# A change to a kernel

A Trainium2 kernel in raw Bass. Each change is traced through the code before it is run; then its result is given, and at the end why.

## The inputs

From the reference program:

~~~python
D_MODEL = 1024
BATCH = 1
SEQ = 512
DEPTH = 1
N_META = 16
EPS = 1e-6
DA_HEADS = 4
DA_HEAD_DIM = 64
DA_V_DIM = 2 * DA_HEAD_DIM
DA_WIDTH = DA_HEADS * DA_V_DIM
ROPE_THETA = 500000.0
ROPE_DIM = DA_HEAD_DIM // 4
Q_BLOCK = 128
GLA_HEADS = 4
GLA_DK = 64
GLA_DV = 128
GLA_WIDTH = GLA_HEADS * GLA_DV
GLA_GATE_RANK = 16
GLA_TAU = 16.0
GLA_CHUNK = 64
MIX_WIDTH = DA_WIDTH + GLA_WIDTH
IN_SIZES = (DA_HEADS * 2 * DA_HEAD_DIM, DA_HEADS * 2 * DA_HEAD_DIM, DA_WIDTH, GLA_HEADS * GLA_DK, GLA_HEADS * GLA_DK, GLA_WIDTH, GLA_WIDTH, GLA_GATE_RANK, GLA_GATE_RANK)
IN_WIDTH = sum(IN_SIZES)
PEER_HEADS = 8
PEER_NKEYS = 128
PEER_EXPERTS = PEER_NKEYS * PEER_NKEYS
PEER_KEY_DIM = 128
PEER_TOPK = 16
PEER_BLOCK = 256
POOL_WINDOWS = (2, 4, 8, 16)
N_POOL_GROUPS = 4
D_POOL = D_MODEL // 2
POOL_GROUP = D_POOL // N_POOL_GROUPS
N_HEADS = 8
D_LAT = D_MODEL // 8
N_IDX_HEADS = 8
D_IDX = 32
INDEX_SCALE = (N_IDX_HEADS ** -0.5) * (D_IDX ** -0.5)
ATTN_SCALE = D_LAT ** -0.5
def setup_inputs(seed=0):
    out = dict(first_inputs(seed))
    for name, value in second_inputs(seed + 1).items():
        if name != "x":
            out[name + "_2"] = value
    return out
def setup_inputs(seed=0):
    import zlib
    import numpy as np
    out = dict(_drawn_inputs(seed))
    spreads = {}
    factors = {'gla_norm_w': 2.697, 'b_gate_2': 8.0, 'kv_norm_g_2': 3.579}
    for name, (base, spread) in spreads.items():
        noise = np.random.default_rng([zlib.crc32(name.encode()), seed]).standard_normal(out[name].shape)
        drawn = base * np.exp(spread * noise) if base else spread * noise
        out[name] = jnp.asarray(drawn.astype(out[name].dtype))
    for name, factor in factors.items():
        out[name] = (out[name] * factor).astype(out[name].dtype)
    return out
~~~

## The kernel

This version passes the check below. Parts that the changes do not touch are left out, as marked.

~~~python
import collections
import itertools
import math
from contextlib import ExitStack
import numpy as np
import concourse.bass as bass
from concourse import mybir
F32 = mybir.dt.float32
F32R = mybir.dt.float32r
BF16 = mybir.dt.bfloat16
U32 = mybir.dt.uint32
ALU = mybir.AluOpType
ACT = mybir.ActivationFunctionType
AX = mybir.AxisListType
P = 128
# ... lines 16 to 18 left out
NT = T // P
META = 16
TM = META + T
# ... lines 22 to 29 left out
DA_HEADS, DA_DIM, DA_V = 4, 64, 128
# ... lines 31 to 36 left out
CONSTS = {}
def _const_layout():
    at = 0
    for name, width in (("ident", P), ("causal", P), ("causal_fill", P), ("iota", P), ("sum_f", P + 2),
# ... lines 41 to 47 left out
def const_table():
# ... lines 49 to 57 left out
    put("ident", np.eye(P, dtype=np.float32))
# ... lines 59 to 79 left out
class Chain:
# ... lines 81 to 90 left out
    def end_loop(self, turns):
        assert self.n - self.start == self.per_turn, (self.n - self.start, self.per_turn)
        self.n = self.start + self.per_turn * turns
        self.turn = None
SEMAPHORES = []
class Scope:
# ... lines 97 to 100 left out
    def sem(self, name):
        sem = self.nc.alloc_semaphore(f"{self.name}_{name}")
# ... lines 103 to 106 left out
class WeightRing:
# ... lines 108 to 127 left out
    def round_hi(self, act, n, slot, turn, width=BANK, rows=SLAB):
        act.wait_ge(self.landed[slot], (turn + 1) * 16)
        act.wait_ge(self.slot_free, n + 1)
        act.activation(self.hi[:, slot, :rows, :width], self.raw[:, slot, :rows, :width], ACT.Copy)\
# ... lines 132 to 148 left out
class Gemm:
    def __init__(self, s, ring, bank, name="", banks=NBANK):
        self.ring, self.bank, self.banks = ring, bank, banks
        self.tile_done, self.bank_free = s.sem(name + "tile_done"), s.sem(name + "bank_free")
        self.slab0, self.tile0 = ring.next, 0
    def plan(self, blocks, turns=1):
# ... lines 155 to 164 left out
        if turns > 1:
# ... lines 166 to 169 left out
        self.slab0 += turns * per[0]
        self.tile0 += turns * per[1]
# ... lines 172 to 225 left out
    def take(self, eng, b, use, turn=0):
# ... lines 227 to 256 left out
    def on_vector(self, dve, chain, use, front=None):
# ... lines 258 to 272 left out
class NormColumns:
    def __init__(self, s, rows, meta, gain_col, hi, lo, ident, bank, xs=None, junk=None,
# ... lines 275 to 278 left out
        self.meta, self.gain, self.hi, self.lo, self.ident, self.bank = meta, gain_col, hi, lo, ident, bank
# ... lines 280 to 288 left out
    def on_scalar(self, act, ready, between=None, after_1=None):
# ... lines 290 to 294 left out
        for k in range(KD):
            act.wait_ge(self.turned, k + 1)
            act.activation(self.hi[:, k, self.cols], self.bank[:, (k + self.turn) % NBANK, :], ACT.Copy,
# ... lines 298 to 330 left out
    def on_tensor(self, pe):
        def turn_token(t, k):
            last = pe.transpose(self.bank[:, (k + self.turn) % NBANK, t * P:(t + 1) * P],
                                self.xs[:, t, k * P:(k + 1) * P], self.ident)
            if t == NT - 1:
                last.then_inc(self.turned, 1)
        def turn_meta(b):
            for k in range(KD):
                last = pe.transpose(self.bank[:, b, k * META:(k + 1) * META],
                                    self.xs[0:META, NT, k * P:(k + 1) * P], self.ident[0:META, 0:META])
# ... lines 341 to 356 left out
def phase_project_1(nc, bank, const, io, life):
    with ExitStack() as ctx:
# ... lines 359 to 379 left out
        S = {n: s.sem(n) for n in names}
        lam_in, lam_prod, lam_sum, lam = (L[n] for n in ("lam_in", "lam_prod", "lam_sum", "lam"))
        ident = const[:, CONSTS["ident"][0]:CONSTS["ident"][1]]
        with ExitStack() as first:
            f = Scope(nc, first, "pn")
            h, junk = f.sb("h", [P, NT + 1, D]), f.sb("junk", [P, D])
            norm = NormColumns(f, h[:, 0:NT, :], h[0:META, NT, :], gain, xh, xl, ident, bank, xs=h, junk=junk,
# ... lines 387 to 455 left out
        def _(act):
# ... lines 457 to 475 left out
            for g in range(4):
                act.wait_ge(S["b_done"], g + 1)
                at_end = CHUNK - 1 if g < 2 else 0
                act.activation(ends[:, g, :], bank[:, SIDE + 1 + g % 2, :]
                               .rearrange("p (c i) -> p c i", i=CHUNK)[:, :, at_end], ACT.Copy)
# ... lines 481 to 491 left out
            for g in range(4):
                act.wait_ge(S["k_turned"], g + 1)
                act.activation(ksT[g].rearrange("p t c -> p (t c)"), bank[:, SIDE + 1 + g % 2, :], ACT.Copy)\
                    .then_inc(S["k_taken"], 1)
            act.wait_ge(S["k_turned"], 5)
            act.activation(kmT[:, :], bank[0:META, SIDE + 1, 0:GK], ACT.Copy).then_inc(S["k_taken"], 1)
            act.wait_ge(S["decayed"], 1)
            for i in range(4):
                round_to(v_b["slab0"] + i + 2)
                if i == 0:
                    act.wait_ge(S["kv_done"], 1)
                    for m in range(2):
                        last = act.activation(st[:, m, 0, :], bank[:, SIDE, m * GLA_DV:(m + 1) * GLA_DV], ACT.Copy,
                                              scale=decay_m[:, m:m + 1])
                    last.then_inc(S["kv_taken"], 1)
                for n in (2 * i, 2 * i + 1):
                    d, cp, half = chunk_units[n]
                    act.wait_ge(S["kv_done"], n + 2)
                    for j in range(2):
                        for m in range(2):
# ... lines 512 to 515 left out
                            last = act.activation(st[:, g, to, :],
                                                  bank[:, SIDE + (n + 1) % 3, (j * 2 + m) * GLA_DV:(j * 2 + m + 1) * GLA_DV],
                                                  ACT.Copy, scale=decay[:, g, ch:ch + 1])
# ... lines 519 to 525 left out
        def _(pe):
# ... lines 527 to 563 left out
            for g in range(4):
# ... lines 565 to 567 left out
                for t in range(NT):
                    last = pe.transpose(bank[:, SIDE + 1 + g % 2, t * P:(t + 1) * P], ks[:, g, t * P:(t + 1) * P], ident)
# ... lines 570 to 572 left out
            for m in range(2):
                last = pe.transpose(bank[0:META, SIDE + 1, m * P:(m + 1) * P], km[:, m, :], ident)
# ... lines 575 to 750 left out
            dve.sem_inc(S["states"], 1)
            def take_output(u):
                t, hp = u // 2, u % 2
                dve.wait_ge(S["o_done"], u + 1)
                out = L["mix_g"][:, t, :].rearrange("p (m hp v) -> p m hp v", m=2, hp=2)[:, :, hp, :]
                dve.tensor_copy(out, bank[:, SIDE + u % 3, 0:2 * GLA_DV].rearrange("p (m v) -> p m v", m=2))\
                    .then_inc(S["o_taken"], 1)
            for u in range(4):
                take_output(u)
            take(gr_b)
            dve.wait_ge(S["lam_landed"], 16 * 4)
            dve.wait_ge(S["norm_w_landed"], 16)
            for n in range(2):
                chain(dve.tensor_tensor(lam_prod[:, n, :], lam_in[:, 2 * n, :], lam_in[:, 2 * n + 1, :], ALU.mult))
            dve.tensor_reduce(lam_sum[:, :], lam_prod[:, :, :], AX.X, ALU.add).then_inc(S["lam_done"], 1)
            for u in range(4, 8):
                take_output(u)
            dve.wait_ge(S["lam_exp"], 1)
            chain(dve.tensor_tensor(lam[:, 0:1], lam[:, 1:2], lam[:, 0:1], ALU.subtract))
            chain(dve.tensor_scalar(lam[:, 0:1], lam[:, 0:1], -LAM_INIT, None, ALU.add))
def first_slab(i):
    return (i + KD // 2 // SLAB) % (KD // SLAB)
def phase_diff_attention(nc, bank, const, io, life):
    with ExitStack() as ctx:
        s = Scope(nc, ctx, "da")
        q, k, km, v, vm, mix, mix_g, gr = (life[n] for n in ("q", "k", "k_m", "v", "v_m", "mix", "mix_g", "gr"))
        qT = s.sb("qT", [P, DA_HEADS, T])
        kT = s.sb("kT", [P, DA_HEADS, TM])
        norm_w, sq, lam = life["norm_w"], s.sb("sq", [P, NT * GLA_HEADS, GLA_DV]), life["lam"]
        ss, root = s.sb("ss", [P, NT * GLA_HEADS]), s.sb("root", [P, NT * GLA_HEADS])
        p = s.sb("p", [P, 2, 2, TM])
        a = s.sb("a", [P, 2, TM])
        aT = s.sb("aT", [P, 2, T])
        aTm = s.sb("aTm", [META, 2, P])
        nmax, total, inv = s.sb("nmax", [P, 4]), s.sb("total", [P, 4]), s.sb("inv", [P, 4])
        q_ready, k_ready = s.sem("q_ready"), s.sem("k_ready")
        squared, mean, rooted = s.sem("squared"), s.sem("mean"), s.sem("rooted")
        q_turned, k_turned = s.sem("q_turned"), s.sem("k_turned")
        scored, maxed, exped, pair_done = s.sem("scored"), s.sem("maxed"), s.sem("exped"), s.sem("pair_done")
        diffed, a_turned, aT_ready = s.sem("diffed"), s.sem("a_turned"), s.sem("aT_ready")
        o_done, o_taken = s.sem("o_done"), s.sem("o_taken")
        vec, own_squared = s.sem("vector_steps"), s.sem("own_squared")
        ident = const[:, CONSTS["ident"][0]:CONSTS["ident"][1]]
        turns = [(hd, t) for hd in range(DA_HEADS) for t in range(NT)]
        def pair(r, c):
            return 2 * c
        def scores_of(r, c):
            return bank[:, pair(r, c):pair(r, c) + 2, :].rearrange("p b n -> p (b n)")[:, 0:TM]
        O_BANK, M_BANK, W_BANK = 4, 5, 6
        LINEAR_FROM = 4
        block = s.block()
        ring, out_ss = life["ring"], life["out_ss"]
        @block.sync
        def _(sp):
            for n in range(SLOTS):
                ring.load(sp, n, n, weight_slab(io["w_out"], first_slab(n), 0))
        @block.gpsimd
        def _(pool):
            ring.open_raw(pool)
            for n in range(SLOTS - 1):
                ring.take_lo(pool, n, n)
        @block.scalar
        def _(act):
            for hd in range(DA_HEADS):
                act.wait_ge(q_turned, hd + 1)
                act.activation(qT[:, hd, :], bank[:, hd, :], ACT.Copy, scale=DA_DIM ** -0.5).then_inc(q_ready, 1)
            act.activation(sq[:, :, :].rearrange("p (t h) v -> p t h v", t=NT),
                           mix_g[:, :, :].rearrange("p t (h v) -> p t h v", h=GLA_HEADS), ACT.Square)\
                .then_inc(squared, 1)
            for r in range(len(turns) + 5):
                if r >= 5:
                    hd, t = turns[r - 5]
                    act.wait_ge(o_taken, r - 4)
                    act.activation(sq[:, 0, :], mix[:, t, hd * DA_V:(hd + 1) * DA_V], ACT.Square,
                                   accum_out=out_ss[:, t * DA_HEADS + hd:t * DA_HEADS + hd + 1]).then_inc(own_squared, 1)
                    act.wait_ge(own_squared, r - 4)
                if 6 <= r < 6 + SLOTS - 1:
                    ring.round_hi(act, r - 6, r - 6, 0)
                if 3 <= r < len(turns) + 3:
                    e = r - 3
                    act.wait_ge(a_turned, e + 1)
                    if e >= 2:
                        act.wait_ge(o_done, e - 1)
                    act.activation(aTm[:, e % 2, :], bank[0:META, M_BANK, 0:P], ACT.Copy)
                    act.activation(aT[:, e % 2, :], bank[:, W_BANK + e % 2, :], ACT.Copy).then_inc(aT_ready, 1)
                if r == 1:
                    act.wait_ge(mean, 1)
                    act.activation(root[:, :], ss[:, :], ACT.Sqrt).then_inc(rooted, 1)
                if r < len(turns):
                    for c in range(2):
                        u = 2 * r + c
                        act.wait_ge(maxed, u + 1)
                        if r >= 2:
                            act.wait_ge(diffed, r - 1)
                        act.activation(p[:, r % 2, c, :], scores_of(r, c), ACT.Exp,
                                       bias=nmax[:, u % 4:u % 4 + 1], accum_out=total[:, u % 4:u % 4 + 1])\
                            .then_inc(exped, 1)
        @block.tensor
        def _(pe):
            def columns(b, hd, src, turned):
                for t in range(NT):
                    last = pe.transpose(bank[:, b, t * P:(t + 1) * P], src[:, t, hd * P:(hd + 1) * P], ident)
                last.then_inc(turned, 1)
            ring.open_slots(pe)
            for hd in range(DA_HEADS):
                columns(hd, hd, q, q_turned)
                columns(DA_HEADS + hd, hd, k, k_turned)
            pe.wait_ge(q_ready, 1)
            for hd in range(DA_HEADS):
                last = pe.transpose(bank[:, 0, hd * META:(hd + 1) * META], km[:, hd * P:(hd + 1) * P],
                                    ident[0:META, 0:META])
            last.then_inc(k_turned, 1)
            pe.wait_ge(q_ready, DA_HEADS)
            pe.wait_ge(k_ready, DA_HEADS + 1)
            def score(r, c):
                hd, t = turns[r]
                u = 2 * r + c
                if r:
                    pe.wait_ge(exped, u - 1)
                cc = slice(c * DA_DIM, (c + 1) * DA_DIM)
                b = pair(r, c)
                pe.matmul(bank[:, b, :], qT[cc, hd, t * P:(t + 1) * P], kT[cc, hd, 0:BANK],
                          start=True, stop=True)
                pe.matmul(bank[:, b + 1, 0:TM - BANK], qT[cc, hd, t * P:(t + 1) * P],
# ... lines 875 to 886 stand in the diff
                if e:
                    pe.wait_ge(o_taken, e)
                o = bank[:, O_BANK, 0:DA_V]
                pe.matmul(o, aTm[:, e % 2, :], vm[:, hd * DA_V:(hd + 1) * DA_V], start=True, stop=False)
                for kt in range(NT):
                    last = pe.matmul(o, aT[:, e % 2, kt * P:(kt + 1) * P],
                                     v[:, kt, hd * DA_V:(hd + 1) * DA_V], start=False, stop=kt == NT - 1)
                last.then_inc(o_done, 1)
# ... lines 895 to 906 stand in the diff
            for hd in range(DA_HEADS):
                dve.wait_ge(k_turned, hd + 1)
                dve.tensor_copy(kT[:, hd, META:TM], bank[:, DA_HEADS + hd, :]).then_inc(k_ready, 1)
            dve.wait_ge(k_turned, DA_HEADS + 1)
            dve.tensor_copy(kT[:, :, 0:META],
                            bank[:, 0, 0:DA_HEADS * META].rearrange("p (h m) -> p h m", m=META))\
                .then_inc(k_ready, 1)
            def norm_sums():
                dve.wait_ge(squared, 1)
                chain(dve.tensor_reduce(ss[:, :], sq[:, :, :], AX.X, ALU.add))
                dve.tensor_scalar(ss[:, :], ss[:, :], 1.0 / GLA_DV, EPS, ALU.mult, ALU.add).then_inc(mean, 1)
            def weigh_linear(r):
                n, t = r, r // GLA_HEADS
                o = mix_g[:, t, r % GLA_HEADS * GLA_DV:(r % GLA_HEADS + 1) * GLA_DV]
                last = dve.scalar_tensor_tensor(o, o, root[:, n:n + 1], norm_w[:, :], ALU.mult, ALU.mult)
                if r % GLA_HEADS == GLA_HEADS - 1:
                    chain(last)
                    dve.tensor_tensor(mix_g[:, t, :], mix_g[:, t, :], gr[:, t, :], ALU.mult)
            def take_output(e):
                hd, t = turns[e]
                dve.wait_ge(o_done, e + 1)
                dve.tensor_copy(mix[:, t, hd * DA_V:(hd + 1) * DA_V], bank[:, O_BANK, 0:DA_V])\
                    .then_inc(o_taken, 1)
            def maximum(r, c):
                u = 2 * r + c
                dve.wait_ge(scored, u + 1)
                if u >= 4:
                    dve.wait_ge(exped, u - 3)
                dve.tensor_reduce(nmax[:, u % 4:u % 4 + 1], scores_of(r, c), AX.X, ALU.max, negate=True)\
                    .then_inc(maxed, 1)
            for r in range(len(turns) + 4):
                if r >= 4:
                    take_output(r - 4)
                if r < len(turns):
                    maximum(r, 0)
                if 1 <= r <= len(turns):
                    e = r - 1
                    o = 2 * (e % 2)
                    dve.wait_ge(exped, 2 * e + 2)
                    if e >= 2:
                        dve.wait_ge(a_turned, e - 1)
                    chain(dve.reciprocal(inv[:, o:o + 2], total[:, o:o + 2]))
                    dve.tensor_scalar(a[:, e % 2, :], p[:, e % 2, 0, :], inv[:, o:o + 1], None, ALU.mult)
                    chain(dve.tensor_tensor(inv[:, o + 1:o + 2], inv[:, o + 1:o + 2], lam[:, 0:1], ALU.mult))
                    dve.scalar_tensor_tensor(a[:, e % 2, :], p[:, e % 2, 1, :], inv[:, o + 1:o + 2],
                                             a[:, e % 2, :], ALU.mult, ALU.add).then_inc(diffed, 1)
                if r < len(turns):
                    maximum(r, 1)
                if r == 0:
                    norm_sums()
                if r == LINEAR_FROM:
                    dve.wait_ge(rooted, 1)
                    chain(dve.reciprocal(root[:, :], root[:, :]))
                if LINEAR_FROM <= r:
                    weigh_linear(r - LINEAR_FROM)
class TurnColumns:
    def __init__(self, s, source, hi, lo, ident, bank, name="t_"):
        self.source, self.hi, self.lo, self.ident, self.bank = source, hi, lo, ident, bank
        self.turned, self.hi_done, self.done = s.sem(name + "turned"), s.sem(name + "hi"), s.sem(name + "done")
    def on_tensor(self, pe, ks):
        for k in ks:
            for t in range(NT):
                last = pe.transpose(self.bank[:, 4 + k % 4, t * P:(t + 1) * P], self.source(k, t), self.ident)
            last.then_inc(self.turned, 1)
    def on_scalar(self, act, ks):
        for k in ks:
            act.wait_ge(self.turned, k + 1)
            act.activation(self.hi[:, k, :], self.bank[:, 4 + k % 4, :], ACT.Copy).then_inc(self.hi_done, 1)
    def on_vector(self, dve, ks):
        for k in ks:
            dve.wait_ge(self.hi_done, k + 1)
            dve.tensor_tensor(self.lo[:, k, :], self.bank[:, 4 + k % 4, :], self.hi[:, k, :].bitcast(F32), ALU.subtract)\
                .then_inc(self.done, 1)
PEER_H, PEER_KEYS, PEER_K = 8, 128, 16
HP = 2 * PEER_H
def phase_mix_out(nc, bank, const, io, life):
    dead = list(SEMAPHORES)
    SEMAPHORES.clear()
    SEMAPHORES.extend(life["ring_sems"])
    with ExitStack() as ctx:
# ... lines 987 to 998 left out
        ident = const[:, CONSTS["ident"][0]:CONSTS["ident"][1]]
# ... lines 1000 to 1004 left out
        turn = TurnColumns(s, source, xh, xl, ident, bank)
# ... lines 1006 to 1087 left out
def place(nc, name, at, shape, dt=F32):
    with ExitStack() as over:
        if at:
            over.enter_context(nc.sbuf_tensor(f"below_{name}", [P, at], F32))
        return over.enter_context(nc.sbuf_tensor(name, shape, dt))
Programs = collections.namedtuple("Programs", "sync gpsimd scalar tensor vector ahead")
def phase_peer(nc, bank, const, io, life):
    with ExitStack() as ctx:
        s = Scope(nc, ctx, "pe")
        h = life["h"]
        K, B = PEER_K, HP // 4
# ... lines 1099 to 1109 left out
        ident = const[:, CONSTS["ident"][0]:CONSTS["ident"][1]]
# ... lines 1111 to 1123 left out
        with ExitStack() as first:
# ... lines 1125 to 1139 left out
            norm = NormColumns(f, h, None, gain, xh, xl, ident, bank, gain_landed=gain_landed, turn=A_BANK)
# ... lines 1141 to 1153 left out
        S = {n: s.sem(n) for n in names}
# ... lines 1155 to 1295 left out
        def on_scalar(act, ahead):
            def split_hi(i):
# ... lines 1298 to 1300 left out
                act.activation(wh[:, i % RING, :], raw[:, i % RAW, :], ACT.Copy).then_inc(S["w_hi"], 1)
            def take_item(i):
                kind, n = stream[i]
                act.wait_ge(S["item_done"], i + 1)
                if kind == "query":
                    if n >= 2:
                        act.wait_ge(S["scored"], n - 1)
                    act.activation(qT[:, n % 2, :], bank[:, A_BANK + i % 2, :], ACT.Copy).then_inc(S["taken"], 1)
# ... lines 1309 to 1312 left out
            def take_scores(n):
# ... lines 1314 to 1317 left out
                act.activation(sc[:, b % 2, :, :].rearrange("p (t i) k -> p t i k", i=4)[:, :, i, :],
                               bank[:, S_BANK + n % 2, :].rearrange("p (t k) -> p t k", t=NT), ACT.Copy)\
# ... lines 1320 to 1323 left out
            def take_spread(g):
# ... lines 1325 to 1328 left out
                act.activation(slices[:, piece % 2, :, n:n + SPREAD].rearrange("p i n -> p n i"),
                               bank[:, G_BANK + g % 4, :].rearrange("p (n i) -> p n i", n=SPREAD), ACT.Copy)\
                    .then_inc(S["spread_taken"], 1)
            def split_hidden(n):
# ... lines 1333 to 1337 left out
                act.activation(hh[:, n % 4, :], a_in[:, n % 4, :], ACT.Copy).then_inc(S["h_hi"], 1)
# ... lines 1339 to 1355 left out
        def on_tensor(pe):
# ... lines 1357 to 1378 left out
            def turn_picks():
                pe.wait_ge(S["picked"], B)
                pe.wait_ge(S["hot_used"], B)
                for j in range(3):
                    last = pe.transpose(bank[:, G_BANK + j, 0:P], pick[:, NT - 1, j, :], ident)
# ... lines 1384 to 1418 left out
        def on_vector(dve, ahead, own, weigh):
# ... lines 1420 to 1451 left out
            def number_lanes():
                dve.tensor_tensor(cell_f[:, 0, :], ident, iota, ALU.mult)
# ... lines 1454 to 1621 left out
        self.banks, self.before = {}, {}
# ... lines 1623 to 1651 left out
def phase_second(nc, bank, io, life):
    with ExitStack() as ctx:
# ... lines 1654 to 1660 left out
        B = 2 * X
# ... lines 1662 to 1674 left out
        score = over("score", B + 18688, [P, NT, TM])
# ... lines 1676 to 1717 left out
        S = {n: s.sem(n) for n in names}
        w_landed = [s.sem(f"w_landed{k}") for k in range(RAW)]
        taken_by = {"act": S["act_taken"], "dve": S["dve_taken"]}
        ident = const[:, CONSTS["ident"][0]:CONSTS["ident"][1]]
# ... lines 1722 to 1727 left out
        norm_2 = NormColumns(Scope(nc, ctx, "s2b"), h, None, gain_2, fh, fl, ident, bank, xs_2, junk_2,
# ... lines 1729 to 1737 left out
        I_BANK, C_BANK, M_BANK = 4, 6, 7
        SC_BANK, T_BANK, O_BANK, PM_BANK = 4, 6, 7, 3
# ... lines 1740 to 1847 left out
        def split_hi(act, i):
# ... lines 1849 to 1851 left out
            act.activation(wh[:, i % RING, 0:width(i)], raw[:, i % RAW, 0:width(i)], ACT.Copy)\
# ... lines 1853 to 1856 left out
        def on_scalar(act):
            def take(i):
# ... lines 1859 to 1871 left out
                elif kind == "weigh":
                    act.activation(wiT[:, :], got[0:IDX_H, :], ACT.Copy).then_inc(S["act_taken"], 1)
                else:
# ... lines 1875 to 1879 left out
                    if len(banks) == 2:
                        act.activation(dst[:, 0:HM], got[:, 0:HM], ACT.Copy)
                        act.activation(dst[:, HM:TM], bank[:, banks[1], 0:HM], ACT.Copy).then_inc(S["act_taken"], 1)
                    else:
                        act.activation(dst, got, ACT.Copy).then_inc(S["act_taken"], 1)
# ... lines 1885 to 1892 left out
            def attend(n):
                if n >= 4:
# ... lines 1895 to 1897 left out
                    act.activation(oh[:, hd, t * P:(t + 1) * P], bank[:, O_BANK, 0:P], ACT.Copy)\
                        .then_inc(S["o_hi"], 1)
                if 3 <= n <= NP + 2:
# ... lines 1901 to 1905 left out
                    act.activation(pTm[:, e % 2, :], bank[0:META, PM_BANK, 0:P], ACT.Copy)
                    act.activation(pT[:, e % 2, 0:(t + 1) * P], bank[:, T_BANK, 0:(t + 1) * P], ACT.Copy)\
# ... lines 1908 to 1943 left out
            for k in range(2):
                for t in range(2):
                    act.activation(xs[:, t, halves[k]], xg[:, t, halves[k]], ACT.Copy, scale=rstd[:, 1, t:t + 1])\
                        .then_inc(S["scaled_a"], 1)
            for k in range(KD):
                act.wait_ge(S["x_turned"], k + 1)
                act.activation(xh[:, k, tokens], bank[:, k, :], ACT.Copy, scale=gain[:, k:k + 1]).then_inc(S["x_hi"], 1)
            act.wait_ge(S["small_landed"], 16 * 5)
            for i in range(N):
# ... lines 1953 to 1967 left out
                if i == at["q", 4]:
                    act.wait_ge(S["c_back"], 1)
                    act.activation(cT[:, META:TM], bank[:, C_BANK, :], ACT.Copy)
                    act.activation(cT[:, 0:META], bank[:, M_BANK, 0:META], ACT.Copy).then_inc(S["c_ready"], 1)
                if i == MIX_AT:
                    act.wait_ge(S["summed"], len(units))
                    for g in range(POOL_GROUPS):
                        act.wait_ge(S["mixed"], g + 1)
                        act.activation(ph[:, g, :], bank[:, 4 + g, :], ACT.Copy, scale=scale[:, g:g + 1])\
                            .then_inc(S["mixed_hi"], 1)
                if i == at["yb", 0]:
                    act.wait_ge(S["conv_done"], 1)
                    act.wait_ge(S["o_lo"], NP)
                    act.activation(vh[:, :, :], conv, ACT.Copy).then_inc(S["conv_hi"], 1)
                if kind == "yc":
                    for d in (2 * n, 2 * n + 1):
                        act.wait_ge(S["summed_c"], d + 1)
                        act.activation(mh[:, d, :], m_sum[:, d, :], ACT.Copy).then_inc(S["m_hi"], 1)
# ... lines 1986 to 1988 left out
                if kind == "up":
                    act.wait_ge(S["hidden"], n + 1)
                    act.activation(ah[:, n, :], hid[:, n % 2, :], ACT.Copy).then_inc(S["a_hi"], 1)
            last_stats.on_scalar(act, lambda e, t: e.wait_ge(S["h_done"], NT + t + 1))
        def on_tensor(pe):
# ... lines 1994 to 2078 left out
            def attend(n):
# ... lines 2080 to 2096 left out
                if 2 <= n <= NP + 1:
# ... lines 2098 to 2102 left out
                    pe.transpose(bank[0:META, PM_BANK, 0:P], p[:, e % 3, 0:META], ident)
                    for kt in range(t + 1):
                        last = pe.transpose(bank[:, T_BANK, kt * P:(kt + 1) * P],
                                            p[:, e % 3, META + kt * P:META + (kt + 1) * P], ident)
# ... lines 2107 to 2119 left out
            def turn_half(e):
                pe.wait_ge(S["scaled_a"], 2 * (e + 1))
                pe.wait_ge(S["scaled_v"], 2 * (e + 1))
                for k in range(e * PART, (e + 1) * PART):
                    for t in range(NT):
                        last = pe.transpose(bank[:, k, t * P:(t + 1) * P], xs[:, t, k * P:(k + 1) * P], ident)
                    last.then_inc(S["x_turned"], 1)
            turn_half(0)
            for i in range(N):
# ... lines 2129 to 2141 left out
                if i == 0:
                    pe.wait_ge(S["scaled_m"], 1)
                    for k in range(KD):
                        last = pe.transpose(bank[:, I_BANK, k * META:(k + 1) * META],
                                            xs[0:META, NT, k * P:(k + 1) * P], ident[0:META, 0:META])
                    last.then_inc(S["x_turned"], 1)
                if i == at["q", 0]:
                    pe.wait_ge(S["act_taken"], plan.count[at["weigh", 0]])
                    for t in range(NT):
                        pe.transpose(bank[:, C_BANK, t * P:(t + 1) * P], craw[:, META + t * P:META + (t + 1) * P],
                                     ident)
                    pe.transpose(bank[0:META, M_BANK, 0:P], craw[:, 0:META], ident)
                    for t in range(NT):
                        last = pe.transpose(bank[:, M_BANK, P + t * IDX_H:P + (t + 1) * IDX_H],
                                            wiT[:, t * P:(t + 1) * P], ident[0:IDX_H, 0:IDX_H])
                    last.then_inc(S["c_turned"], 1)
                if i == at["q", 3]:
                    pe.wait_ge(S["c_done"], NT + 1)
                    for t in range(NT):
                        pe.transpose(bank[:, C_BANK, t * P:(t + 1) * P], c[:, t, :], ident)
                    pe.transpose(bank[:, M_BANK, 0:META], cm[:, :], ident[0:META, 0:META]).then_inc(S["c_back"], 1)
# ... lines 2163 to 2186 left out
        def on_vector(dve):
            chain = Chain(dve, S["vector_steps"])
            def index_sum(n):
                t, hd = units[n]
                dve.wait_ge(S["relued"], n + 1)
                got, acc = rel[:, n % 2, 0:seen(t)], score[:, t, 0:seen(t)]
# ... lines 2193 to 2198 left out
            def own_scores():
                dve.wait_ge(S["summed"], len(units))
                for t in range(NT):
                    own = score[:, t, META + t * P:seen(t)]
                    last = dve.tensor_tensor(own, own, causal, ALU.mult)
                chain(last)
                for t in range(NT):
                    own = score[:, t, META + t * P:seen(t)]
                    last = dve.tensor_tensor(own, own, causal_fill, ALU.add)
                chain(last)
            def strike_8():
                for t in range(NT):
                    last = dve.max(best[:, t, :], score[:, t, 0:seen(t)])
                chain(last)
                for t in range(NT):
                    work = score[:, t, 0:seen(t)]
                    last = dve.match_replace(work, best[:, t, :], work, NEG)
                chain(last)
            def make_bias():
                for t in range(NT):
                    last = dve.tensor_scalar(bias[:, t, 0:seen(t)], score[:, t, 0:seen(t)], 2 * NEG / 3, 1.0,
# ... lines 2220 to 2334 left out
            for i in range(N):
# ... lines 2336 to 2346 left out
                if i == at["q", 1]:
                    dve.wait_ge(S["c_turned"], 1)
                    dve.tensor_scalar(wi[:, :, :],
                                      bank[:, M_BANK, P:P + NT * IDX_H].rearrange("p (t h) -> p t h", t=NT),
                                      INDEX_SCALE, None, ALU.mult).then_inc(S["wi_ready"], 1)
                    dve.tensor_copy(cm[:, :], bank[0:META, M_BANK, 0:P])
# ... lines 2353 to 2405 left out
        bank = whole.enter_context(nc.psum_tensor("bank", [P, NBANK, BANK], F32))
# ... lines 2407 to 2520 left out
~~~

## The check

Each version is built for the chip and then run in the instruction-level simulator with its race detector on. The run must end, and the outputs must be finite and agree with the reference within bounds. A version can fail by a data race, a semaphore race, a deadlock, NaN or inf, wrong values, a read of memory that it has not written, or a refusal by the build. The simulator fills memory that was never written with NaN and refuses most reads of bytes that still belong to an earlier tile.

## Change 1, to the kernel above

~~~diff
--- before.py
+++ after.py
@@ -875,12 +875,14 @@
                           kT[cc, hd, BANK:TM], start=True, stop=True).then_inc(scored, 1)
             def turn_weights(e):
                 pe.wait_ge(diffed, e + 1)
+                if e >= 2:
+                    pe.wait_ge(aT_ready, e - 1)
+                for kt in range(NT):
+                    pe.transpose(bank[:, W_BANK + e % 2, kt * P:(kt + 1) * P],
+                                 a[:, e % 2, META + kt * P:META + (kt + 1) * P], ident)
+            def turn_meta_weights(e):
                 pe.wait_ge(aT_ready, e)
-                pe.transpose(bank[0:META, M_BANK, 0:P], a[:, e % 2, 0:META], ident)
-                for kt in range(NT):
-                    last = pe.transpose(bank[:, W_BANK + e % 2, kt * P:(kt + 1) * P],
-                                        a[:, e % 2, META + kt * P:META + (kt + 1) * P], ident)
-                last.then_inc(a_turned, 1)
+                pe.transpose(bank[0:META, M_BANK, 0:P], a[:, e % 2, 0:META], ident).then_inc(a_turned, 1)
             def weigh_values(e):
                 hd = turns[e][0]
                 pe.wait_ge(aT_ready, e + 1)
@@ -895,12 +897,14 @@
             for r in range(len(turns) + 3):
                 if r < len(turns):
                     score(r, 0)
-                if r >= 3:
-                    weigh_values(r - 3)
+                if 2 <= r <= len(turns) + 1:
+                    turn_weights(r - 2)
                 if r < len(turns):
                     score(r, 1)
                 if 2 <= r <= len(turns) + 1:
-                    turn_weights(r - 2)
+                    turn_meta_weights(r - 2)
+                if r >= 3:
+                    weigh_values(r - 3)
         @block.vector
         def _(dve):
             chain = Chain(dve, vec)
~~~

### Trace

1. Hunks in order.
 - Hunk 1: `turn_weights(e)` loses `pe.wait_ge(aT_ready, e)` and its `a_turned` increment. It gains `aT_ready >= e-1` for e >= 2, and writes bank `W_BANK + e%2` (6 or 7) from `a[:, e%2, META:]`.
 - Hunk 1, second part: `turn_meta_weights(e)` waits `aT_ready >= e`, writes bank 5 on partitions 0:16 from `a[:, e%2, 0:META]`, and increments `a_turned`.
 - Hunk 2: the tensor order per turn r becomes score(r,0), turn(r-2), score(r,1), meta(r-2), weigh(r-3). Before, it was score(r,0), weigh(r-3), score(r,1), turn(r-2).

2. Is bank 6 or 7 free at the weakened wait? The reader is `act.activation(aT[:, e % 2, :], bank[:, W_BANK + e % 2, :]...).then_inc(aT_ready, 1)`, one increment per e. For e=2 the wait is 1, so copy 0 out of bank 6 has completed. For e=9 it is 8, so copies 0..7 are complete, and copy 7 used bank 7. For e=15 it is 14, so copy 13 is done. Scalar may still read the other bank (copy e-1), which is a different bank and so no collision.

3. The first two turns have no such wait. Banks 6 and 7 earlier held the k columns of heads 2 and 3, read by the vector copies into `kT`. `pe.wait_ge(k_ready, DA_HEADS + 1)` stands before the loop and covers those reads.

4. Bank 5: meta(e) waits `aT_ready >= e`. The `aTm` copy of e-1 precedes the incrementing `aT` copy on the strict FIFO scalar queue, so it has finished reading bank 5. At e=0 the value is 0, and the last reader of bank 5, the k copy for head 1, is behind `k_ready` 5.

5. Does `a_turned` still mean both parts are turned? The increment now hangs on the meta transpose, issued after the four W transposes and after score(r,1). The Trainium skill's TensorE page says matmuls start and complete in program order, transposes being matmuls, so the increment covers banks 6/7 and 5. Scalar reads both only after `a_turned >= e+1`.

6. Source `a[:, e%2, :]`: turn(e) waits `diffed >= e+1`, and meta(e) sits later on the same queue, so it inherits that. Vector overwrites the slot for e+2 only after `a_turned >= e+1` (its line waits e-1 with its own e), now signalled after both reads. That closes the reuse.

7. Slot reuse in `aT` and `aTm`: copy e waits `o_done >= e-1`, so weigh(e-2) is finished. Moving weigh later does not alter the meaning of that count. weigh(e) keeps `aT_ready >= e+1` and `o_taken >= e`, so bank 4 has been drained.

8. Could the later weigh or earlier turn close a cycle? Trip r=2: turn(0) needs diffed 1, from vector turn 1 after maximum(1,0) and exped 2. These need score(1,0) and turn-0 scores only, all issued. meta(0) passes at 0.
 Trip r=3: turn(1) needs diffed 2 from vector turn 2, which needs score(2,0) and exped 4. meta(1) needs aT_ready 1: scalar turn 3 copies e=0 before its exps, with a_turned 1 from trip 2. Its earlier exp(2,1) needs score(2,1) and diffed 1, both available. weigh(0) then passes.

9. Middle trip r=9: turn(7) needs diffed 8 from vector turn 8. That turn takes output 4 (o_done 5, weigh(4) at trip 7) and waits a_turned 6 (meta(5), trip 7). meta(7) needs aT_ready 7 from scalar turn 9: o_taken 5 (weigh(4)), a_turned 7 (trip 8), o_done 5. weigh(6) needs o_taken 6 from vector turn 9, which takes output 5, whose weigh(5) was in trip 8. Every need points to an earlier trip or an earlier part of this one. Scalar's `round_hi` waits concern the ring and do not depend on this order.

10. Last trips: r=16 turns 14 and weighs 13; r=17 turns 15 and weighs 14; r=18 weighs 15. Scalar copy 15 is at its turn 18 and take_output(15) at vector turn 19. Both counts reach 16.

11. Score banks 0..3: score(r,1) still waits `exped >= 2r`, so banks 2,3 are free; score matmuls between the transposes touch other banks. The weigh group in bank 4 remains contiguous, its first matmul with `start=True`, so no flag clearing falls inside it. Operands and shapes are those of the old lines.

12. Weighing: no ordering gap or cycle appears. The riskiest new access is the early write to bank 6/7 while scalar may be one copy behind; `pe.wait_ge(aT_ready, e - 1)` closes it, with `k_ready` for the first two turns. The forecast is a pass.

Verdict before the run: it passes the check (chance of passing: 95 in 100).

### Result

The version passed the check.

## Why change 1 passed

A near version failed with a data race:

~~~text
PsumBankConflict: PSUM bank conflict (core 0): Activation READ(bank) and the earlier PE WRITE(bank) both use PSUM bank 5, partitions 0-31, and nothing orders them: the earlier instruction is PE instruction #1121 and engine Activation is only synchronized with PE instructions through #1118.
Prior Instruction I-2290 :  PE Matmult wait:S[da_diffed]>=2 out=[dt.float32@bank_set+2688:[[4096, 16], [1, 128]]] in=[dt.float32@b1c_const_set:[[2452, 128], [1, 128]], dt.float32@da_a_set+528:[[1056, 128], [1, 16]]] start_tensor_calc=True stop_tensor_calc=True is_transpose=True tile_size=(128, 32) tile_position=(0, 0) 
[cut]
~~~

From that version to this one:

~~~diff
--- before.py
+++ after.py
@@ -832,5 +832,5 @@
                     if e >= 2:
                         act.wait_ge(o_done, e - 1)
-                    act.activation(aTm[:, e % 2, :], bank[0:META, M_BANK, e % 2 * P:(e % 2 + 1) * P], ACT.Copy)
+                    act.activation(aTm[:, e % 2, :], bank[0:META, M_BANK, 0:P], ACT.Copy)
                     act.activation(aT[:, e % 2, :], bank[:, W_BANK + e % 2, :], ACT.Copy).then_inc(aT_ready, 1)
                 if r == 1:
@@ -878,9 +878,10 @@
                 if e >= 2:
                     pe.wait_ge(aT_ready, e - 1)
-                pe.transpose(bank[0:META, M_BANK, e % 2 * P:(e % 2 + 1) * P], a[:, e % 2, 0:META], ident)
                 for kt in range(NT):
-                    last = pe.transpose(bank[:, W_BANK + e % 2, kt * P:(kt + 1) * P],
-                                        a[:, e % 2, META + kt * P:META + (kt + 1) * P], ident)
-                last.then_inc(a_turned, 1)
+                    pe.transpose(bank[:, W_BANK + e % 2, kt * P:(kt + 1) * P],
+                                 a[:, e % 2, META + kt * P:META + (kt + 1) * P], ident)
+            def turn_meta_weights(e):
+                pe.wait_ge(aT_ready, e)
+                pe.transpose(bank[0:META, M_BANK, 0:P], a[:, e % 2, 0:META], ident).then_inc(a_turned, 1)
             def weigh_values(e):
                 hd = turns[e][0]
@@ -901,4 +902,6 @@
                 if r < len(turns):
                     score(r, 1)
+                if 2 <= r <= len(turns) + 1:
+                    turn_meta_weights(r - 2)
                 if r >= 3:
                     weigh_values(r - 3)
~~~

Bank 5 is the weak place: every turn's meta weights pass through it, while `W_BANK + e % 2` alternates between banks 6 and 7. The near version gave bank 5 two column halves and transposed into it with only `pe.wait_ge(aT_ready, e - 1)`, and no such wait for `e < 2`. Its message shows this. The write is at `bank_set+2688`, which is 5 * 512 + 128, the odd half. Its source is `da_a_set+528`, slot 1, and its wait is `S[da_diffed]>=2`, so it is e = 1. The scalar read it meets is likely the `aTm` copy of e = 0 from columns 0 to 127. The bytes differ, but the bank and partitions 0-31 are the same.

The rule that decides the case is in the message and in the Trainium skill's PSUM page: two engines must be ordered per bank and 32-partition quadrant, not per address.

Here `turn_meta_weights` has `pe.wait_ge(aT_ready, e)`. The increment sits on the `aT` copy, issued after the `aTm` copy on the FIFO scalar queue, so all earlier reads of bank 5 are finished. The scalar read of e in turn waits `a_turned >= e + 1`, now incremented by the meta transpose, the last of the five. The next write to bank 5 waits for that read's own count. The weaker wait guards only banks 6 and 7, where it names the last reader of the same bank.

On a chip. No chip run of this version is shown, and a pass in the simulator leaves that open.

The trace in hindsight. The forecast was right. Step 4 decided it, with step 5 for the moved `a_turned` and step 2 for banks 6 and 7. The recounts agree: at trip 9, `meta(7)` needs `aT_ready` 7 from scalar turn 9, which needs `o_taken` 5 and `a_turned` 7, all from trips 7 and 8; the last trip is 18. Step 9's remark that `round_hi` does not depend on this order leans on `WeightRing` lines left out; the pass settles that doubt for the simulator. Step 12 called the early write to banks 6 and 7 the riskiest access, while the near run shows that bank 5 was the place that broke, and step 4 had already closed it.

To carry over. When a transpose is moved earlier under a weaker wait, sort its targets by PSUM bank and 32-partition quadrant: a bank that alternates can wait for the turn before last, but a bank used every turn in the same quadrant must wait for the last turn's read, even if the columns are disjoint.
